# A change to a kernel

A Trainium2 kernel in raw Bass. Each change is traced through the code before it is run; then its result is given, and at the end why.

## The inputs

From the reference program:

~~~python
D_MODEL = 1024
BATCH = 1
SEQ = 128
DEPTH = 2
DEC_BATCH = 1
DEC_SEQ = 256
PAST_LEN = 128
GRID_W = 64
N_EVEN = (DEPTH + 1) // 2
N_ODD = DEPTH // 2
EPS = 1e-6
GN_EPS = 64e-5
ROPE_BASE = 10000.0
Q_BLOCK = 128
H_A = 4
DK_A = 64
DV_A = 128
ALPHA_RANK = 16
GATE_NORM = 16.0
CHUNK = 64
H_B = 8
N_B = 64
W_LORA = 64
A_LORA = 64
G_LORA = 128
H_C = 8
Q_RANK = 256
KV_RANK = 128
NOPE_C = 64
ROPE_C = 32
DV_C = 64
H_D = 4
DH_D = 64
DV_D = 128
N_EXPERTS = 16
N_GROUPS = 4
EXPERTS_PER_GROUP = N_EXPERTS // N_GROUPS
TOP_K = 2
D_FF_EXPERT = 512
MIX_WIDTH = H_A * DV_A + H_B * N_B
EVEN_SPLITS = (H_A * DK_A, H_A * DK_A, H_A * DV_A, H_A * DV_A, 2 * ALPHA_RANK,
               H_B * N_B, H_B * N_B, H_B * N_B, 2 * W_LORA, 2 * A_LORA, G_LORA)
ODD_SPLITS = (Q_RANK, KV_RANK, ROPE_C, H_D * 2 * DH_D, H_D * 2 * DH_D, H_D * DV_D)
EVEN_COLS = sum(EVEN_SPLITS)
ODD_COLS = sum(ODD_SPLITS)
kernel_name = 'hybrid_diffusion_prefix_trunk_step'
~~~

The reference program's inputs, by name, type and shape:

~~~text
x_prompt: float32 [1, 128, 1024]
x_sample: float32 [1, 256, 1024]
state_gla: float32 [1, 1, 2, 4, 64, 128]
state_rwkv: float32 [1, 1, 2, 8, 64, 64]
cache_mla_ckv: float32 [1, 1, 128, 128]
cache_mla_krope: float32 [1, 1, 128, 32]
cache_diff_k: float32 [1, 1, 4, 2, 128, 64]
cache_diff_v: float32 [1, 1, 4, 128, 128]
c: float32 [1, 1024]
c_ctx: float32 [1024]
norm_g: float32 [2, 2, 1024]
w_mod: float32 [2, 1024, 6144]
b_mod: float32 [2, 6144]
ev_w_in: float32 [1, 1024, 3488]
gla_a_up: float32 [1, 2, 16, 256]
gla_a_b: float32 [1, 2, 256]
gla_o_g: float32 [1, 128]
rw_w0: float32 [1, 2, 512]
rw_w2: float32 [1, 2, 64, 512]
rw_a0: float32 [1, 2, 512]
rw_a2: float32 [1, 2, 64, 512]
rw_g2: float32 [1, 128, 512]
rw_kk: float32 [1, 512]
rw_ka: float32 [1, 512]
rw_rk: float32 [1, 8, 64]
rw_gn_g: float32 [1, 512]
rw_gn_b: float32 [1, 512]
ev_w_out: float32 [1, 1024, 1024]
od_w_in: float32 [1, 1024, 1952]
mla_qa_g: float32 [1, 256]
mla_q_up: float32 [1, 256, 768]
mla_kva_g: float32 [1, 128]
mla_kv_up: float32 [1, 128, 1024]
mla_qn_g: float32 [1, 96]
mla_kn_g: float32 [1, 96]
diff_qn_g: float32 [1, 64]
diff_kn_g: float32 [1, 64]
diff_lam: float32 [1, 4, 64]
diff_subln_g: float32 [1, 128]
od_w_out: float32 [1, 1024, 1024]
moe_w_router: float32 [1024, 16]
moe_b_router: float32 [16]
moe_w_gate: float32 [2, 16, 1024, 512]
moe_w_up: float32 [2, 16, 1024, 512]
moe_w_down: float32 [2, 16, 512, 1024]
~~~

## The kernel

This version passes the check below. Parts that the changes do not touch are left out, as marked.

~~~python
import math
from contextlib import ExitStack
import concourse.bass as bass
from concourse import mybir
F32 = mybir.dt.float32
I32 = mybir.dt.int32
ALU = mybir.AluOpType
ACT = mybir.ActivationFunctionType
AX = mybir.AxisListType
P = 128
D = 1024
KD = D // P
TILES = 3
NTOK = TILES * P
CH = 64
EPS = 1e-6
GN_EPS = 64e-5
NE = 16
FF = 512
# ... lines 20 to 22 left out
EWL, EAA, EGL, EAL, EKB, ER, EQ, EK_, EVB, EV, EG, EVEN = 0, 128, 256, 384, 416, 928, 1440, 1696, 1952, 2464, 2976, 3488
OCQ, OCKV, OKR, OQD, OKD, OVD, ODD = 0, 256, 384, 416, 928, 1440, 1952
RW = math.exp(-0.5)
# ... lines 26 to 37 left out
GRP = 32
# ... lines 39 to 44 left out
FS = 384
# ... lines 46 to 74 left out
def build(nc, io, known):
    seen = {}
    count = {"pe": 0, "act": 0, "dve": 0, "pool": 0}
    with ExitStack() as ctx:
        def sb(name, cols, rows=P):
            return ctx.enter_context(nc.sbuf_tensor(name, [rows, cols], F32))
        sems = {}
        def sem(name):
            if name not in sems:
                sems[name] = ctx.enter_context(nc.semaphore(name))
            return sems[name]
        for e in count:
            sem(e)
        def tick(engine, *name):
            count[engine] += 1
            if name:
                seen[name] = (engine, count[engine])
            return sem(engine), 1
        def when(*name):
            engine, value = known.get(name, ("pe", 1)) if known is not None else ("pe", 1)
            if known and name not in known:
                raise KeyError(name)
            return sem(engine), value
# ... lines 98 to 105 left out
        PB = ctx.enter_context(nc.psum_tensor("PB", [P, 8, 512], F32))
# ... lines 107 to 115 left out
        small = sb("small", 256)
# ... lines 117 to 125 left out
        def C(name, lo=0, n=None):
            s, w = _C[name]
            return cst[:, s + lo:s + (w if n is None else lo + n)]
# ... lines 129 to 138 left out
        ident = C("ident")
# ... lines 140 to 148 left out
        E = take(2 * EVEN).rearrange("p (t n) -> p t n", t=2)
        rowsE = take(NROW_E)
        oG = take(2 * 512).rearrange("p (t n) -> p t n", t=2)
        yR = take(2 * 512).rearrange("p (t n) -> p t n", t=2)
        kkn = take(2 * 512).rearrange("p (t n) -> p t n", t=2)
        loT = take(2 * 512).rearrange("p (t j n) -> p t j n", t=2, j=4)
# ... lines 155 to 160 left out
        TQ = take(4 * 512)
        TT = TQ.rearrange("p (j a n) -> p j a n", j=4, a=4)
        RH, UU, WW = [TQ[:, 512 * n:512 * n + 512].rearrange("p (h n) -> p h n", h=8) for n in range(3)]
# ... lines 164 to 169 left out
        aup = take(512)
        w2 = take(512)
        a2 = take(512)
        tmpE = take(512), take(512)
        gla_gain = take(128)
        rw_gains = gate[:, 3 * D:4 * D]
        g2w = gate[:, 2 * D:2 * D + 512]
# ... lines 177 to 183 stand in the diff
        GT = spare[:, 1792:2304].rearrange("p (a h n) -> p a h n", a=2, h=4)
        att = spare[:, 2304:2560].rearrange("p (h n) -> p h n", h=4)
# ... lines 186 to 241 left out
        def R(rows, name, lo=0, n=None):
            s, w = _R[name]
            return rows[:, s + lo:s + (w if n is None else lo + n)]
        EARLY_MODS = 4
        mods_unit = {(0, 0): (0, 4), (0, 1): (0, 5), (1, 0): (0, 6), (1, 1): (0, 7), (1, 2): (0, 8), (1, 3): (0, 9)}
# ... lines 247 to 257 left out
        first, three = len(stream), EARLY_MODS + 7
# ... lines 259 to 286 left out
        half = NE // 2
# ... lines 288 to 303 left out
        units = [[(0, 0), (0, 1)], [(0, 0), (1, 1), (1, 0), (0, 1)]]
        block = ctx.enter_context(nc.Block())
        @block.sync
        def _(sp):
# ... lines 308 to 322 left out
            def experts(l):
# ... lines 324 to 340 left out
                sp.wait_ge(*when("rows", l))
# ... lines 342 to 346 left out
                with sp.If(n_extra > 0):
# ... lines 348 to 350 left out
                    with sp.Fori(0, NX) as i:
# ... lines 352 to 354 left out
                        sp.dma_start(xb[0:CAP, 0, :], Xd[bass.ds(i * CAP + XROW, CAP), :]).then_inc(X["rows"][0][0], 16)
# ... lines 356 to 364 left out
            for t in range(TILES):
                sp.dma_start(xv[:, t, :], io["x"][t]).then_inc(sem("ld_x"), 16)
            load(*stream[1])
            sp.dma_start(cst[:, :], io["consts"]).then_inc(sem("ld_const"), 16)
# ... lines 369 to 375 left out
            for t in range(TILES):
                sp.wait_ge(*when("x_moe", 1, t))
                sp.dma_start(io["y"][t], xv[:, t, :]).then_inc(sem("st_y"), 16)
            sp.wait_ge(sem("st_y"), TILES * 16)
        @block.gpsimd
        def _(pool):
            def dma(dst, src, name):
                pool.dma_start(dst, src).then_inc(sem(name), 16)
            dma(cols[:, :], io["cols"], "ld_cols")
            nc.gpsimd.memset(aup, 0.0).then_inc(*tick("pool", "aup0"))
            nc.gpsimd.memset(SG, 0.0).then_inc(*tick("pool", "SG0"))
            nc.gpsimd.memset(SR, 0.0).then_inc(*tick("pool", "SR0"))
# ... lines 388 to 394 stand in the diff
            dma(a2, io["rw_a2"], "ld_even")
            dma(g2w, io["rw_g2"], "ld_gain")
            dma(rw_gains, io["rows_gain"][0:1024].partition_broadcast(P), "ld_gain")
            dma(gla_gain, io["rows_gain"][1024:1152].partition_broadcast(P), "ld_gain")
# ... lines 399 to 402 left out
            def level_blocks(g, n, q, v, lvl):
# ... lines 404 to 413 left out
                if v == 1:
# ... lines 415 to 417 left out
                    nc.gpsimd.tensor_tensor(XT, bc(C("eye"), 1, 4), XT, ALU.subtract).then_inc(*tick("pool", "XT", *w, 0))
# ... lines 419 to 423 left out
            def gla_kept(g, n, d, step):
# ... lines 425 to 427 left out
                else:
                    pool.wait_ge(*when("g_dec", g, n))
# ... lines 430 to 433 left out
            def prep(g, n, a, name, i):
                pool.wait_ge(*when(name, g, n))
                k = tok[n % 2]
                rows = kkn[:, i, :] if a == 0 else E[:, i, ER:ER + 512]
                mul(k[:, a, :], k[:, a, :], rows, "tok" + name, g, n)
# ... lines 439 to 520 left out
        def _(pe):
            reader = [None] * 8
            def claim(b, *name):
                if reader[b] is not None:
                    pe.wait_ge(*when(*reader[b]))
                reader[b] = name
            def mm(out, lhsT, rhs, start=True, stop=True, **k):
                return nc.tensor.matmul(out, lhsT, rhs, start=start, stop=stop, **k)
# ... lines 529 to 533 left out
            def mod_rows(l, n, h, bank):
                w = slot[where[("modr", l, n)]]
                if h == 0:
                    chunk_landed("modr", l, n)
                    claim(bank, "mrow", l, n)
                for j in range(4):
                    ins = mm(PB[32 * j:32 * j + 32, bank, :], scTv[:, 4 * h + j, :], w[:, 4 * h + j, :], h == 0, h == 1)
                if h == 1:
                    ins.then_inc(*tick("pe", "modr", l, n))
            def mod_columns(l, n, bank, b, at=0):
                pe.wait_ge(*when("mrow", l, n))
                if at == 0:
                    claim(bank, "modT", l, n)
                reader[bank] = ("modT", l, n)
                for j in range(4):
                    ins = mm(PB[:, bank, at + 2 * j:at + 2 * j + 2], mrow[:, b, 128 * j:128 * j + 128], C("fold"))
                ins.then_inc(*tick("pe", "modp", l, n))
            def spread_gates(l, s, ns=range(4)):
                for n in ns:
# ... lines 553 to 555 left out
                    mm(PB[:, bank, :], C("ones"), diag[s][:, n, :]).then_inc(*tick("pe", "spread", l, s, n))
# ... lines 557 to 656 left out
            def gla_rates(g, i):
                pe.wait_ge(*when("loT", g, i))
# ... lines 659 to 662 left out
            def gla_sums(g, n):
                i, d = units[g][n]
                inc, rest = (C("le"), C("gt")) if d == 0 else (C("ge"), C("lt"))
                la = LA[:, i, 256 * d:256 * d + 256]
                pe.wait_ge(*when("la", g, i))
                claim(7, "g_exp", g, n)
                mm(PB[:, 7, 0:256], inc, la)
                mm(PB[:, 7, 256:512], rest, la).then_inc(*tick("pe", "gcum", g, n))
# ... lines 671 to 682 stand in the diff
                claim(7, "GT", g, n)
                for a in range(2):
                    for h in range(4):
                        ins = both(lambda c, r: mm(PB[r, 7, 256 * a + 64 * h:256 * a + 64 * h + 64], tg[r, a, 64 * h:64 * h + 64],
# ... lines 687 to 694 left out
            def gla_add(g, n, step):
                i, d = units[g][n]
                r = slice(64, 128) if (step, 1 - step)[d] else slice(0, 64)
                if step == 0:
                    pe.wait_ge(*when("gend", g, n))
                claim(7, "gS", g, n, step)
                for h in range(4):
                    for e in range(2):
                        ins = mm(PB[64 * e:64 * e + 64, 7, 128 * h:128 * h + 128], tg[r, 2, 64 * h:64 * h + 64],
                                 E[r, i, EV + 128 * h:EV + 128 * h + 128])
                ins.then_inc(*tick("pe", "gu", g, n, step))
            def gla_read(g, n, step):
                i, d = units[g][n]
                r = slice(64, 128) if (step, 1 - step)[d] else slice(0, 64)
                if step == 0:
                    pe.wait_ge(*when("gatt", g, n))
                    claim(6, "gout", g, n)
                    for h in range(4):
                        both(lambda c, r: mm(PB[r, 6, 128 * h:128 * h + 128], att[r, h, :], E[r, i, EV + 128 * h:EV + 128 * h + 128],
                                             h == 0, False, skip_group_check=True))
                else:
                    pe.wait_ge(*when("gS", g, n, 0))
                for h in range(4):
                    ins = mm(PB[r, 6, 128 * h:128 * h + 128], GT[r, 0, h, :], SG[r, d, h, :], False, h == 3, skip_group_check=True)
                ins.then_inc(*tick("pe", "gr", g, n, step))
            def both(op):
                for c in range(2):
                    ins = op(c, slice(64 * c, 64 * c + 64))
                return ins
# ... lines 724 to 738 stand in the diff
                claim(banks[0], "e_exc", *u)
                mm(PB[:, banks[0], :], exc, lw).then_inc(*tick("pe", "sum_exc", *u))
                claim(banks[1], "e_dec", *u)
                mm(PB[:, banks[1], :], inc, lw).then_inc(*tick("pe", "sum_inc", *u))
            def turns(g, n):
# ... lines 744 to 747 left out
                for j in range(4):
                    claim(TURN[j], "TT", g, n, j)
                    for a in range(4):
                        ins = tp(PB[:, TURN[j], 128 * a:128 * a + 128], k[:, a, 128 * j:128 * j + 128])
                    ins.then_inc(*tick("pe", "tT", g, n, j))
            def gram(g, n):
# ... lines 754 to 760 stand in the diff
                        T = TT[:, 2 * q + jj, :, :]
                        for a in range(2):
                            for b in range(2):
                                k = slice(64 * b, 64 * b + 64)
# ... lines 765 to 778 stand in the diff
                                               right[r, 4 * q + m, :]))
# ... lines 780 to 782 left out
            def masked(h, a, ar):
                at = 256 * (h // 2 % 2) + 128 * a + 64 * ar
                return G4[:, 2 * (h // 4) + h % 2, at:at + 64]
            def levels(g, n, last):
                i, d = units[g][n]
                def between(q):
# ... lines 789 to 808 stand in the diff
                        gla_att(g, n)
                        gla_add(g, n, 0)
                        if not last:
# ... lines 812 to 823 stand in the diff
                        pe.wait_ge(*when("XT", g, n, q, v - 1))
# ... lines 825 to 830 left out
            def solve(g, n):
                i, d = units[g][n]
                k = tok[n % 2]
                for q in range(2):
# ... lines 835 to 841 left out
                    pe.wait_ge(*when("RH", g, n))
                    claim(4 + q, "U", g, n, q)
                    product(4 + q, 0, q, XT8, RH).then_inc(*tick("pe", "uu", g, n, q))
                claim(2, "S", g, n, 1)
                claim(3, "Y", g, n)
                for h in range(8):
                    both(lambda c, r: mm(PB[64 - 64 * c:128 - 64 * c, 2, 64 * h:64 * h + 64], k[r, 3, 64 * h:64 * h + 64],
# ... lines 849 to 858 stand in the diff
                    for h in range(4 * q, 4 * q + 4):
                        both(lambda c, r: mm(PB[r, 1, 64 * h:64 * h + 64], WW[r, place(h), :], k[r, 2, 64 * h:64 * h + 64]))
# ... lines 861 to 867 stand in the diff
                        both(lambda c, r: mm(PB[64 - 64 * c:128 - 64 * c, 2, 64 * h:64 * h + 64], k[r, 2, 64 * h:64 * h + 64],
# ... lines 869 to 875 stand in the diff
                r = slice(64 * c, 64 * c + 64)
# ... lines 877 to 887 left out
                out.then_inc(*tick("pe", "yy", g, n, step))
# ... lines 889 to 893 left out
            def even_gate(g, i, bank, *reads):
                pe.wait_ge(sem("ld_gain"), 48)
                claim(bank, *reads)
                mm(PB[:, bank, :], loT[:, i, 2, :], g2w).then_inc(*tick("pe", "gm", g, i))
# ... lines 898 to 935 left out
            def rows_T(L, i, c, b):
                pe.wait_ge(*loads_of(L, L["rows"][0][b], L["rows"][1], i, c))
# ... lines 938 to 943 left out
            def strips(bank, stat, cap, w, lo, hi, start, stop):
                rows = [stat[:, GRP * s:GRP * s + GRP] for s in range(cap // GRP)]
# ... lines 946 to 954 left out
            def gate_up(L, i, c, b, cap):
# ... lines 956 to 959 left out
                first = FS if cap == CAP else FF // 2
# ... lines 961 to 993 left out
            def experts(l):
                L = base_loop[l]
                def banks_free(*banks):
                    for b in banks:
                        if reader[b] is not None:
                            pe.wait_ge(*when(*reader[b]))
# ... lines 1000 to 1079 left out
            def attend():
                units = [(t, m) for t in range(TILES) for m in range(16)]
# ... lines 1082 to 1179 left out
            for g, tiles in enumerate(((0,), (1, 2))):
                for t in tiles:
                    for b in range(2):
                        pe.wait_ge(*when("hT", 0, 0, t, b))
                def ahead(n):
# ... lines 1185 to 1191 stand in the diff
                    if n == 1:
                        for i in range(len(tiles)):
# ... lines 1194 to 1222 left out
                for n in range(len(units[g])):
                    last = n + 1 == len(units[g])
# ... lines 1225 to 1254 left out
        def _(act):
# ... lines 1256 to 1258 left out
            def fn(out, in_, f, *name, **k):
                step(nc.scalar.activation(out, in_, f, **k), *name)
# ... lines 1261 to 1291 left out
            def modulated(l, s, tiles=range(TILES)):
                for t in tiles:
                    act.wait_ge(*when("xnT", l, s, t, 1))
                    cond = 0 if t == 0 else 1
                    for k in range(4, 8):
                        fn(hTv[:, k, t * P:(t + 1) * P], PB[:, 7, 128 * (k - 4):128 * (k - 4) + 128], ACT.Identity,
                           *(("hT", l, s, t, 1) if k == 7 else ()), scale=mulAv[:, l, s, k, cond:cond + 1],
                           bias=modTv[:, l, 24 * s + k, cond:cond + 1])
# ... lines 1300 to 1383 left out
            def mod_row(l, n, bank, b):
                act.wait_ge(*when("modr", l, n))
                fn(mrow[:, b, :], PB[:, bank, :], ACT.Copy, "mrow", l, n)
# ... lines 1387 to 1393 left out
            def gla_sums(g, n):
                s = 1.0 / 16
                act.wait_ge(*when("gcum", g, n))
                if n:
                    act.wait_ge(*when("gu", g, n - 1, 1))
                fn(tg[:, 0, :], PB[:, 7, 0:256], ACT.Exp, scale=s, bias=C("bias", 7, 1))
                fn(tg[:, 1, :], PB[:, 7, 0:256], ACT.Exp, scale=-s)
                fn(tg[:, 2, :], PB[:, 7, 256:512], ACT.Exp, "g_exp", g, n, scale=s)
            def totals(g, n):
# ... lines 1403 to 1412 stand in the diff
                    act.wait_ge(*when("gr", g, n - 1, 1))
                fn(GT.rearrange("p a h n -> p (a h n)"), PB[:, 7, :], ACT.Copy, "GT", g, n)
            def prep(g, n, part, banks):
                u, k, d = (g, n), tok[n % 2], units[g][n][1]
                if part == 0:
                    act.wait_ge(*when("zw", *u))
                    if n:
                        act.wait_ge(*when("totals", g, n - 1))
                    fn(tmpE[0], PB[:, banks[0], :], ACT.Tanh, "lw", *u, scale=0.5)
                    act.wait_ge(*when("za", *u))
                    if n:
                        act.wait_ge(*when("tokm", g, n - 1))
                    fn(tmpE[1], PB[:, banks[1], :], ACT.Tanh, "aa", *u, scale=0.5)
                elif part == 1:
                    act.wait_ge(*when("sum_exc", *u))
                    if n > 1:
                        act.wait_ge(*when("uu", g, n - 2, 1))
                    fn(k[:, 0, :], PB[:, banks[0], :], ACT.Exp, "e_exc", *u, scale=-RW / 2, bias=C("bias", 3 * d, 1))
                    act.wait_ge(*when("sum_inc", *u))
                    fn(k[:, 1, :], PB[:, banks[1], :], ACT.Exp, "e_inc", *u, scale=-RW / 2, bias=C("bias", 3 * d + 2, 1))
                else:
                    act.wait_ge(*when("rates", *u))
                    fn(tmpE[1], PB[:, banks[1], :], ACT.Exp, "e_dec", *u, scale=RW / 2, bias=C("bias", 3 * d + 1, 1))
            def turns(g, n):
                for j in (0, 2):
                    act.wait_ge(*when("tT", g, n, j))
                    fn(TT[:, j, :, :].rearrange("p a n -> p (a n)"), PB[:, TURN[j], :], ACT.Copy, "TT", g, n, j)
# ... lines 1440 to 1458 stand in the diff
                            silu_gate(1, 0)
# ... lines 1460 to 1462 left out
                    if v == 4 and not last:
# ... lines 1464 to 1473 stand in the diff
            def gla_root(g, i):
# ... lines 1475 to 1478 left out
            def rows_copy(L, i, c, b):
                act.wait_ge(*steps_of(L, "xT_p", i, c))
                act.wait_ge(*steps_of(L, "gu", i, c - L["k"]))
                nc.scalar.activation(xT[:, b, 0:4 * CAP], PB[:, 0, 0:4 * CAP], ACT.Copy).then_inc(L["S"]["xT_a"], 1)
# ... lines 1483 to 1487 left out
            def store(L, i, c, b, row, cap):
# ... lines 1489 to 1491 left out
                nc.scalar.activation(yb[:, b, 0:n], PB[:, 6, 0:n], ACT.Copy).then_inc(L["S"]["y_a"], 1)
                act.wait_ge(*steps_of(L, "y_a", i, c))
                act.wait_ge(*steps_of(L, "y_v", i, c))
                act.dma_start(Yd[row, 0:2 * n], yb[0:cap, b, 0:2 * n]).then_inc(L["stores"][0][b], 16)
# ... lines 1496 to 1503 left out
            def experts(l):
                L = base_loop[l]
                rows_copy(L, None, 0, 0)
                nc.scalar.activation(xT[:, 0, 4 * CAP:8 * CAP], PB[:, 1, 0:4 * CAP], ACT.Copy).then_inc(L["S"]["xT_v"], 1)
# ... lines 1508 to 1553 left out
            for g, tiles in enumerate(((0,), (1, 2))):
# ... lines 1555 to 1586 left out
                    gla_rates(g, i)
                if g == 0:
# ... lines 1589 to 1598 stand in the diff
                end("act", f"units{g}")
            act.wait_ge(*when("gm", 1, 0))
# ... lines 1601 to 1605 left out
            for l in range(2):
                if l == 1:
# ... lines 1608 to 1619 left out
                    for u in range(16, 48):
# ... lines 1621 to 1632 left out
                        scale = (96 if m < 8 else 64) ** -0.5
                        fn(prob[:, u % 2, 0:n], PB[:, SCORES[u % 4], 0:n], ACT.Exp, "prob", u,
                           bias=small[:, 64 + u % 4:65 + u % 4], scale=scale, accum_out=small[:, 240 + u % 4:241 + u % 4])
# ... lines 1636 to 1668 left out
        def _(dve):
# ... lines 1670 to 1673 left out
            def tt(out, a, b, op, *name):
                step(V.tensor_tensor(out, a, b, op), *name)
# ... lines 1676 to 1680 left out
            def cp(out, a, *name):
                step(V.tensor_copy(out, a), *name)
# ... lines 1683 to 1689 left out
            def mod_chunk(l, n, bank, at=0):
                dve.wait_ge(*when("modp", l, n))
                tt(modTv[:, l, 4 * n:4 * n + 4, :], PB[:, bank, at:at + 8].rearrange("p (j c) -> p j c", c=2),
                   bc(cols[:, COL_BM + 48 * l + 4 * n:COL_BM + 48 * l + 4 * n + 4], 2, 2), ALU.add, "modT", l, n)
                for s in range(2):
                    if n == 6 * s + 3:
                        ng = bc(cols[:, COL_NG + 8 * (2 * l + s):COL_NG + 8 * (2 * l + s) + 8], 2, 2)
                        stt(mulAv[:, l, s, :, :], modTv[:, l, 24 * s + 8:24 * s + 16, :], 1.0, ng, ALU.add, ALU.mult,
                            "mulA", l, s)
# ... lines 1699 to 1769 left out
            def gla_state(g, n, step):
                d = units[g][n][1]
                dve.wait_ge(*when("kept", g, n, step))
                dve.wait_ge(*when("gu", g, n, step))
                if step:
                    dve.wait_ge(*when("gr", g, n, 1))
# ... lines 1776 to 1788 stand in the diff
                if part == 0:
                    dve.wait_ge(*when("aa", *u))
                    if n > 1:
                        dve.wait_ge(*when("ms", g, n - 2, 0))
                    stt(k[:, 2, :], tmpE[1], 1.0, kkn[:, i, :], ALU.add, ALU.mult)
                elif part == 1:
                    stt(k[:, 3, :], tmpE[1], -1.0, R(rowsE, "rw_ka"), ALU.add, ALU.mult, "rates", *u)
                elif part == 2:
                    stt(k[:, 3, :], k[:, 3, :], 2.0, E[:, i, EKB:EKB + 512], ALU.add, ALU.mult)
                elif part == 3:
                    dve.wait_ge(*when("e_dec", *u))
                    tt(k[:, 2, :], k[:, 2, :], tmpE[1], ALU.mult)
                    tt(k[:, 3, :], k[:, 3, :], tmpE[1], ALU.mult, "tokm", *u)
                else:
                    dve.wait_ge(*when("e_exc", *u))
                    tt(k[:, 0, :], k[:, 0, :], kkn[:, i, :], ALU.mult, "toke_exc", *u)
                    dve.wait_ge(*when("e_inc", *u))
                    tt(k[:, 1, :], k[:, 1, :], E[:, i, ER:ER + 512], ALU.mult, "toke_inc", *u)
            def turns(g, n):
                for j in (1, 3):
                    dve.wait_ge(*when("tT", g, n, j))
                    cp(TT[:, j, :, :].rearrange("p a n -> p (a n)"), PB[:, TURN[j], :], "TT", g, n, j)
            def gram(g, n):
# ... lines 1812 to 1827 stand in the diff
                for v in range(1, 6):
                    if v == 4:
                        gla_att(g, n)
                    for q in range(2):
# ... lines 1832 to 1835 left out
                               ALU.subtract, "X", g, n, q, v)
                        dve.wait_ge(*when("dxt", g, n, q, v))
# ... lines 1838 to 1844 stand in the diff
                        if v == 1:
# ... lines 1846 to 1851 left out
                            rwkv_scaled(1, 1, tmpE[1])
# ... lines 1853 to 1862 stand in the diff
                i, d = units[g][n]
                c = (step, 1 - step)[d]
                r = slice(64 - 64 * c, 128 - 64 * c)
                new = SM if step == 0 else SR
# ... lines 1867 to 1878 stand in the diff
                red(v, h8(tmp, 4))
                ts(v, v, 1.0 / 128, EPS, ALU.mult, ALU.add, "var", "og", g, i)
# ... lines 1881 to 1946 left out
            def route(l):
# ... lines 1948 to 1952 left out
                rank, f0, f1, gw, row, ge = w(48), w(48), w(48), w(48), w(48), w(48)
# ... lines 1954 to 1985 left out
                place = v16(PB[:, 3, 0:48])
# ... lines 1987 to 2039 left out
                V.tensor_copy(xT[:, b, 4 * CAP:8 * CAP], PB[:, 1, 0:4 * CAP]).then_inc(L["S"]["xT_v"], 1)
# ... lines 2041 to 2044 left out
                V.tensor_tensor(hid[:, b, 0:n], sil[:, b, 0:n], PB[:, 4 + b, 0:n], ALU.mult).then_inc(L["S"]["hid"], 1)
# ... lines 2046 to 2048 left out
                V.tensor_copy(hidT[:, b, 0:KF * cap], PB[:, 0, 0:KF * cap]).then_inc(L["S"]["hT_v"], 1)
# ... lines 2050 to 2053 left out
                V.tensor_copy(yb[:, b, n:2 * n], PB[:, 7, 0:n]).then_inc(L["S"]["y_v"], 1)
# ... lines 2055 to 2307 left out
            for g, tiles in enumerate(((0,), (1, 2))):
                if g == 0:
                    step(V.memset(loT[32:64, :, 3, :], 1.0))
# ... lines 2311 to 2317 stand in the diff
                    if g and n == 0:
# ... lines 2319 to 2347 left out
                first = [i not in [k for k, d in units[g][:n]] for n, (i, d) in enumerate(units[g])]
                for n in range(len(units[g])):
                    turns(g, n)
                    if n:
# ... lines 2352 to 2361 stand in the diff
                    dve.wait_ge(*when("state_out_p"))
                    cp(stg, PB[:, 0, :].rearrange("p (h n) -> p h n", h=8), "state_out")
                    cp(small[:, 72:73], small[:, 70:71], "state_out_T")
# ... lines 2365 to 2395 left out
def constants():
# ... lines 2397 to 2409 left out
    row, col = np.arange(P)[:, None] % CH, np.arange(CH)[None, :]
# ... lines 2411 to 2431 left out
    for kind, dim in (("c", 32), ("d", 64)):
        half = dim // 2
# ... lines 2434 to 2443 left out
def layout(i):
# ... lines 2445 to 2453 left out
    a["x"] = np.concatenate([i["x_prompt"].reshape(1, P, D), i["x_sample"].reshape(2, P, D)], 0)
    cc = np.stack([column(i["c_ctx"]), column(i["c"][0])], 2).reshape(P, 16)
    a["cols"] = np.concatenate([cc, column(i["norm_g"].reshape(-1)), column(i["b_mod"].reshape(-1))], 1)
# ... lines 2457 to 2462 stand in the diff
        for m, n in enumerate(("moe_w_gate", "moe_w_up")):
            a[f"w_moe{l}{m}"] = i[n][l].reshape(NE, KD, P, FF).transpose(0, 2, 1, 3).reshape(NE, P, CHUNK)
# ... lines 2465 to 2471 stand in the diff
    a["b_router"] = i["moe_b_router"]
# ... lines 2473 to 2479 stand in the diff
    a["mla_q_up"] = i["mla_q_up"][0]
    a["mla_kv_up"] = i["mla_kv_up"][0]
# ... lines 2482 to 2486 left out
def program(nc, shapes, known):
    io = {n: nc.dram_tensor(f"in_{n}", s, F32, kind="ExternalInput").ap() for n, s in shapes.items()}
    for n, s in _OUTS.items():
        io[n] = nc.dram_tensor(f"out_{n}", s, F32, kind="ExternalOutput").ap()
# ... lines 2491 to 2506 left out
~~~

## The check

Each version is built for the chip and then run in the instruction-level simulator with its race detector on. The run must end, and the outputs must be finite and agree with the reference within bounds. A version can fail by a data race, a semaphore race, a deadlock, NaN or inf, wrong values, a read of memory that it has not written, or a refusal by the build. The simulator fills memory that was never written with NaN and refuses most reads of bytes that still belong to an earlier tile.

## Change 1, to the kernel above

~~~diff
--- before.py
+++ after.py
@@ -177,7 +177,8 @@
         stg = G4[:, 0, :].rearrange("p (h n) -> p h n", h=8)
         def place(h):
             return 4 * (h // 4) + 2 * (h % 2) + h // 2 % 2
-        BIAS, TURN = 33, (0, 1, 4, 5)
+        TURN = (0, 1, 4, 5)
+        BIAS = [(33, 65), (64, 34)]
         spare = ring[:, 2 * CHUNK:3 * CHUNK]
         LA = spare[:, 0:1024].rearrange("p (t n) -> p t n", t=2)
         tg = spare[:, 1024:1792].rearrange("p (a n) -> p a n", a=3)
@@ -388,7 +389,8 @@
             pool.wait_ge(w_land[where["modr", 0, 2]], landed["modr", 0, 2])
             dma(rowsE, io["rows_even"].partition_broadcast(P), "ld_even")
             pool.wait_ge(*when("aup0"))
-            dma(aup[32:37, :], io["rows_bias"], "ld_even")
+            dma(aup[32:35, :], io["rows_bias"][0:3], "ld_even")
+            dma(aup[64:66, :], io["rows_bias"][3:5], "ld_even")
             for d in range(2):
                 dma(aup[16 * d:16 * d + 16, 256 * d:256 * d + 256], io["gla_a_up"][d], "ld_even")
             dma(w2, io["rw_w2"], "ld_even")
@@ -671,12 +673,13 @@
             def totals(g, n):
                 i, d = units[g][n]
                 la, lw = LA[:, i, 256 * d:256 * d + 256], tmpE[0]
-                claim(6, "e_wc", g, n)
+                pe.wait_ge(*when("la", g, i))
+                claim(1, "e_wc", g, n)
                 for h in range(8):
-                    both(lambda c, r: mm(PB[64 - 64 * c:128 - 64 * c, 6, 16 + h:17 + h], lw[r, 64 * h:64 * h + 64], C("ones")[r, 0:1]))
+                    both(lambda c, r: mm(PB[64 - 64 * c:128 - 64 * c, 1, 16 + h:17 + h], lw[r, 64 * h:64 * h + 64], C("ones")[r, 0:1]))
                 for h in range(4):
                     for e in range(2):
-                        ins = mm(PB[64 * e:64 * e + 64, 6, 2 * h:2 * h + 2], la[:, 64 * h:64 * h + 64], C("half"))
+                        ins = mm(PB[64 * e:64 * e + 64, 1, 2 * h:2 * h + 2], la[:, 64 * h:64 * h + 64], C("half"))
                 ins.then_inc(*tick("pe", "totals", g, n))
             def gla_turn(g, n):
                 pe.wait_ge(*when("gqk", g, n))
@@ -724,15 +727,18 @@
             def prep(g, n, part, banks):
                 i, d = units[g][n]
                 u = (g, n)
-                r = slice(64 * d, 64 * d + 64)
                 inc, exc = (C("le"), C("lt")) if d == 0 else (C("ge"), C("gt"))
                 if part == 0:
                     pe.wait_ge(*when("loT", g, i))
-                    for m, (w, bank) in enumerate(((w2, banks[0]), (a2, banks[1]))):
-                        claim(bank, ("lw", "aa")[m], *u)
-                        row = BIAS + 2 * m + d
-                        mm(PB[:, bank, :], ident[:, row:row + 1].broadcast_to([P, P]), aup, True, False)
-                        mm(PB[:, bank, :], loT[r, i, m, :], w[r, :], False, True).then_inc(*tick("pe", ("zw", "za")[m], *u))
+                    claim(banks[0], "lw", *u)
+                    claim(banks[1], "aa", *u)
+                    rows = [slice(64 * d, 64 * d + 64), slice(64 - 64 * d, 128 - 64 * d)]
+                    for m, bank in enumerate(banks):
+                        row = BIAS[d][m]
+                        mm(PB[:, bank, :], ident[rows[m], row:row + 1].broadcast_to([64, P]), aup[rows[m], :], True, False)
+                    for m, (w, bank) in enumerate(zip((w2, a2), banks)):
+                        mm(PB[:, bank, :], loT[rows[m], i, m, :], w[rows[m], :], False, True)\
+                            .then_inc(*tick("pe", ("zw", "za")[m], *u))
                     return
                 lw = tmpE[0]
                 pe.wait_ge(*when("lw", *u))
@@ -754,7 +760,9 @@
                 for q in range(2):
                     for j in (2 * q, 2 * q + 1):
                         pe.wait_ge(*when("TT", g, n, j))
-                    first, low = ((6, 0), (4, 2))[q]
+                    if q:
+                        gram_low(g, n)
+                    first = (6, 4)[q]
                     for b in range(2):
                         claim(first + b, "G", g, n, q)
                     for jj in range(2):
@@ -765,14 +773,15 @@
                                 ins = both(lambda c, r: mm(PB[r, first + b, 256 * jj + 128 * a:256 * jj + 128 * a + 128],
                                                            T[k, 2 + a, r], T[k, 0:2, r]))
                     ins.then_inc(*tick("pe", "gram", g, n, q))
+            def gram_low(g, n):
+                for b in range(2):
+                    claim(2 + b, "L0", g, n, 1)
+                for j in range(4):
+                    T = TT[:, j, :, :]
                     for b in range(2):
-                        claim(low + b, "L0", g, n, q)
-                    for jj in range(2):
-                        T = TT[:, 2 * q + jj, :, :]
-                        for b in range(2):
-                            k = slice(64 * b, 64 * b + 64)
-                            ins = both(lambda c, r: mm(PB[r, low + b, 64 * jj:64 * jj + 64], T[k, 0, r], T[k, 2, r]))
-                    ins.then_inc(*tick("pe", "gramL", g, n, q))
+                        k = slice(64 * b, 64 * b + 64)
+                        ins = both(lambda c, r: mm(PB[r, 2 + b, 64 * j:64 * j + 64], T[k, 0, r], T[k, 2, r]))
+                ins.then_inc(*tick("pe", "gramL", g, n))
             def product(bank, at, q, left, right):
                 for m in range(4):
                     ins = both(lambda c, r: mm(PB[r, bank, at + 64 * m:at + 64 * m + 64], left[r, 4 * q + m, :],
@@ -789,20 +798,15 @@
                     if q == 0:
                         for p in range(2):
                             pe.wait_ge(*when("G", g, n, p))
-                        claim(6, "RH", g, n)
+                        claim(2, "RH", g, n)
                         for h in range(8):
-                            ins = both(lambda c, r: mm(PB[r, 6, 64 * place(h):64 * place(h) + 64], masked(h, 1, 0)[r, :],
+                            ins = both(lambda c, r: mm(PB[r, 2, 64 * place(h):64 * place(h) + 64], masked(h, 1, 0)[r, :],
                                                        values(i, h)[r, :]))
                         ins.then_inc(*tick("pe", "rh", g, n))
-                        gla_sums(g, n)
-                        for h in range(2):
-                            mod_rows(*mods_unit[g, n], h, 2)
-                    if q == 1:
-                        totals(g, n)
+                    if q == 1 and not last:
+                        prep(g, n + 1, 0, (2, 3))
                     if q == 2:
-                        mod_columns(*mods_unit[g, n], 3, 0)
-                        if not last:
-                            prep(g, n + 1, 0, (2, 3))
+                        mod_columns(*mods_unit[g, n], 6, 0)
                     if q == 3:
                         gla_turn(g, n)
                     if q == 5:
@@ -812,12 +816,17 @@
                             prep(g, n + 1, 1, (2, 3))
                     if q == 7:
                         gla_read(g, n, 0)
+                totals(g, n)
+                mod_rows(*mods_unit[g, n], 0, 6)
                 for v in range(1, 6):
                     for q in range(2):
                         pe.wait_ge(*when("X", g, n, q, v - 1))
                         pe.wait_ge(*when("LJ", g, n, q, v))
                         claim(q, "T1", g, n, q, v)
                         product(q, 0, q, LJ8, X8).then_inc(*tick("pe", "t1", g, n, q, v))
+                        if (v, q) == (1, 0):
+                            mod_rows(*mods_unit[g, n], 1, 6)
+                            gla_sums(g, n)
                     between(2 * v - 2)
                     for q in range(2):
                         pe.wait_ge(*when("T1", g, n, q, v))
@@ -849,10 +858,12 @@
                                          values(i, h)[r, :], h == 0, False, skip_group_check=True))
                     both(lambda c, r: mm(PB[r, 3, 64 * h:64 * h + 64], masked(h, 1, 1)[r, :], values(i, h)[r, :], h == 0, False,
                                          skip_group_check=True))
+                gla_add(g, n, 1)
                 claim(0, "QT", g, n)
                 for h in range(8):
                     both(lambda c, r: mm(PB[r, 0, 64 * h:64 * h + 64], k[r, 1, 64 * h:64 * h + 64], ident[r, r], h == 0, False,
                                          skip_group_check=True))
+                gla_read(g, n, 1)
                 claim(1, "MT", g, n)
                 for q in range(2):
                     pe.wait_ge(*when("W", g, n, q))
@@ -861,7 +872,6 @@
                         ins = both(lambda c, r: mm(PB[r, 0, 64 * h:64 * h + 64], WW[r, place(h), :], masked(h, 0, 1)[r, :], False,
                                                    h == 7, skip_group_check=True))
                 ins.then_inc(*tick("pe", "maps", g, n))
-                gla_add(g, n, 1)
                 for q in range(2):
                     pe.wait_ge(*when("U", g, n, q))
                     for h in range(4 * q, 4 * q + 4):
@@ -869,7 +879,6 @@
                                              UU[r, place(h), :], False, False, skip_group_check=True))
                         both(lambda c, r: mm(PB[r, 3, 64 * h:64 * h + 64], masked(h, 0, 1)[r, :], UU[r, place(h), :], False, False,
                                              skip_group_check=True))
-                gla_read(g, n, 1)
             def chain(g, n, step):
                 i, d = units[g][n]
                 c = (step, 1 - step)[d]
@@ -1185,7 +1194,7 @@
                     if (g, n) == (0, 0):
                         norm(0, 0, (1, 2))
                     if (g, n) == (0, 3):
-                        pe.wait_ge(sem("ld_even"), 16 * 6)
+                        pe.wait_ge(sem("ld_even"), 16 * 7)
                     if g and n == 1:
                         even_mixed_T(0, 0, 0)
                         mods_beside(n)
@@ -1403,10 +1412,10 @@
                 act.wait_ge(*when("totals", g, n))
                 if n:
                     act.wait_ge(*when("kept", g, n - 1, 1))
-                fn(small[:, 16:24], PB[:, 6, 0:8], ACT.Exp, "g_dec", g, n, scale=1.0 / 16)
+                fn(small[:, 16:24], PB[:, 1, 0:8], ACT.Exp, "g_dec", g, n, scale=1.0 / 16)
                 if n:
                     act.wait_ge(*when("S", g, n - 1, 1))
-                fn(small[:, 32:40], PB[:, 6, 16:24], ACT.Exp, "e_wc", g, n, scale=-RW / 2, bias=C("bias", 6, 1))
+                fn(small[:, 32:40], PB[:, 1, 16:24], ACT.Exp, "e_wc", g, n, scale=-RW / 2, bias=C("bias", 6, 1))
             def gla_turn(g, n):
                 act.wait_ge(*when("gT", g, n))
                 if n:
@@ -1440,19 +1449,18 @@
             def set_of(ap, q):
                 return ap[:, 4 * q:4 * q + 4, :].rearrange("p h n -> p (h n)")
             def levels(g, n, last):
+                totals(g, n)
                 for v in range(1, 6):
                     for q in range(2):
                         act.wait_ge(*when("t1", g, n, q, v))
                         fn(set_of(T18, q), PB[:, q, 0:256], ACT.Copy, "T1", g, n, q, v)
                     if v == 1:
                         act.wait_ge(*when("rh", g, n))
-                        fn(RH.rearrange("p h n -> p (h n)"), PB[:, 6, :], ACT.Copy, "RH", g, n, scale=-1.0)
+                        fn(RH.rearrange("p h n -> p (h n)"), PB[:, 2, :], ACT.Copy, "RH", g, n, scale=-1.0)
+                        mod_row(*mods_unit[g, n], 6, 0)
                         gla_sums(g, n)
-                        mod_row(*mods_unit[g, n], 2, 0)
-                    if v == 2:
-                        totals(g, n)
-                        if not last:
-                            prep(g, n + 1, 0, (2, 3))
+                    if v == 2 and not last:
+                        prep(g, n + 1, 0, (2, 3))
                     if v == 3:
                         gla_turn(g, n)
                         if g and last:
@@ -1464,10 +1472,16 @@
                         prep(g, n + 1, 1, (2, 3))
                     if v == 5 and not last:
                         prep(g, n + 1, 2, (2, 3))
-            def solve(g, n):
+            def chain_out(g, n):
+                act.wait_ge(*when("yy", g, n, 1))
+                fn(yR[:, units[g][n][0], :], PB[:, 3, :], ACT.Copy, "Y", g, n)
+            def solve(g, n, first):
                 for q in range(2):
                     act.wait_ge(*when("ww", g, n, q))
                     fn(set_of(WW, q), PB[:, q, 0:256], ACT.Copy, "W", g, n, q, scale=-1.0)
+                if first[n]:
+                    act.wait_ge(*when("gr", g, n, 1))
+                    fn(oG[:, units[g][n][0], :], PB[:, 6, :], ACT.Copy, "gout", g, n)
                 act.wait_ge(*when("maps", g, n))
                 fn(QT.rearrange("p h n -> p (h n)"), PB[:, 0, :], ACT.Copy, "QT", g, n)
             known_n = {"norm": TILES, "kk": 8, "oy": 8, "dd": 4}
@@ -1589,10 +1603,13 @@
                     act.wait_ge(*when("zeros"))
                     act.dma_start(Xd.rearrange("(b p) d -> p b d", p=80), bc(zeros[0:80, :], 1, ROWS // 80))\
                         .then_inc(sem("xd_zero"), 16)
+                first = [i not in [k for k, d in units[g][:n]] for n, (i, d) in enumerate(units[g])]
                 for n in range(len(units[g])):
                     turns(g, n)
+                    if n and first[n - 1]:
+                        chain_out(g, n - 1)
                     levels(g, n, n + 1 == len(units[g]))
-                    solve(g, n)
+                    solve(g, n, first)
                     if g == 0 and n == 0:
                         act.dma_start(Yd[XROW:ROWS, :].rearrange("(b p) d -> p b d", p=CAP), bc(zeros[0:CAP, :], 1, NX))\
                             .then_inc(sem("xd_zero"), 16)
@@ -1776,13 +1793,10 @@
                 else:
                     dve.wait_ge(*when("gr", g, n, 0))
                 tt(SG[:, d, :, :], kept, PB[:, 7, :].rearrange("p (h n) -> p h n", h=4), ALU.add, "gS", g, n, step)
-            def gla_out(g, n, first):
+            def gla_out(g, n):
                 i = units[g][n][0]
                 dve.wait_ge(*when("gr", g, n, 1))
-                if first:
-                    cp(oG[:, i, :], PB[:, 6, :], "gout", g, n)
-                else:
-                    tt(oG[:, i, :], oG[:, i, :], PB[:, 6, :], ALU.add, "gout", g, n)
+                tt(oG[:, i, :], oG[:, i, :], PB[:, 6, :], ALU.add, "gout", g, n)
             def prep(g, n, part):
                 i, d = units[g][n]
                 u, k = (g, n), tok[n % 2]
@@ -1812,16 +1826,16 @@
                 d = units[g][n][1]
                 tri, lvl_t = (C("tri0"), C("lvl1")) if d == 0 else (C("tri1"), C("lvl0"))
                 for q in range(2):
-                    first, low = ((6, 0), (4, 2))[q]
+                    first = (6, 4)[q]
                     dve.wait_ge(*when("gram", g, n, q))
                     for b in range(2):
                         tt(G4[:, 2 * q + b, :].rearrange("p (x n) -> p x n", x=4),
                            PB[:, first + b, :].rearrange("p (x n) -> p x n", x=4), bc(tri, 1, 4), ALU.mult,
                            *(("G", g, n, q) if b else ()))
-                    dve.wait_ge(*when("gramL", g, n, q))
+                    dve.wait_ge(*when("gramL", g, n))
                     X = X8[:, 4 * q:4 * q + 4, :]
                     tt(X.rearrange("p (b j) n -> p b j n", b=2),
-                       PB[:, low:low + 2, 0:128].rearrange("p b (j n) -> p b j n", j=2),
+                       PB[:, 2:4, 128 * q:128 * q + 128].rearrange("p b (j n) -> p b j n", j=2),
                        bc(bc(lvl_t[:, 0:64], 1, 2), 1, 2), ALU.mult, "L0", g, n, q)
                     tt(X, bc(C("eye"), 1, 4), X, ALU.subtract, "X", g, n, q, 0)
             def levels(g, n, last):
@@ -1838,7 +1852,7 @@
                         tt(XT8[:, m4, :], XT8[:, m4, :], PB[:, 4 + q, 0:256].rearrange("p (h n) -> p h n", h=4),
                            ALU.subtract, "XT", g, n, q, v)
                     if v == 1:
-                        mod_chunk(*mods_unit[g, n], 3)
+                        mod_chunk(*mods_unit[g, n], 6)
                     if v > 2 and not last:
                         prep(g, n + 1, v - 3)
                     if g and last:
@@ -1853,10 +1867,13 @@
                 gla_state(g, n, 0)
                 if not last:
                     prep(g, n + 1, 3)
-            def solve(g, n):
+            def solve(g, n, first):
                 for q in range(2):
                     dve.wait_ge(*when("uu", g, n, q))
                     cp(UU[:, 4 * q:4 * q + 4, :].rearrange("p h n -> p (h n)"), PB[:, 4 + q, 0:256], "U", g, n, q)
+                gla_state(g, n, 1)
+                if not first:
+                    gla_out(g, n)
                 dve.wait_ge(*when("maps", g, n))
                 tt(MT, bc(C("eye"), 1, 8), PB[:, 1, :].rearrange("p (h n) -> p h n", h=8), ALU.add, "MT", g, n)
             def chain(g, n, step, first):
@@ -1867,12 +1884,9 @@
                 wc = small[:, 32:40]
                 dve.wait_ge(*when("ms", g, n, step))
                 tt(new[r, :, :], PB[r, 2, :].rearrange("p (h n) -> p h n", h=8), bc(wc[r, :], 2, 64), ALU.mult, "S", g, n, step)
-                if step:
+                if step and not first:
                     dve.wait_ge(*when("yy", g, n, 1))
-                    if first:
-                        cp(yR[:, i, :], PB[:, 3, :], "Y", g, n)
-                    else:
-                        tt(yR[:, i, :], yR[:, i, :], PB[:, 3, :], ALU.add, "Y", g, n)
+                    tt(yR[:, i, :], yR[:, i, :], PB[:, 3, :], ALU.add, "Y", g, n)
             def gla_squares(g, i, tmp):
                 o, v = oG[:, i, :], small[:, 40:44]
                 tt(tmp, o, o, ALU.mult)
@@ -2311,7 +2325,7 @@
                 def ahead(n):
                     if (g, n) == (0, 0):
                         modulated(0, 0, (1, 2))
-                        dve.wait_ge(sem("ld_even"), 16 * 6)
+                        dve.wait_ge(sem("ld_even"), 16 * 7)
                     if g and n in (1, 2, 3):
                         for ln in mods_chunk[n - 1]:
                             mod_chunk(*ln, {1: 4, 2: 4, 3: 7}[n])
@@ -2352,10 +2366,8 @@
                         chain(g, n - 1, 1, first[n - 1])
                     gram(g, n)
                     levels(g, n, n + 1 == len(units[g]))
-                    solve(g, n)
+                    solve(g, n, first[n])
                     chain(g, n, 0, first[n])
-                    gla_state(g, n, 1)
-                    gla_out(g, n, first[n])
                 chain(g, n, 1, first[n])
                 end("dve", f"units{g}")
                 if g == 0:
@@ -2457,6 +2469,7 @@
     a["w_mod"] = np.stack([blocks(i["w_mod"][l]) for l in range(2)])
     q, k, v, g, al, r, kb, vb, wl, aa, gl = np.split(i["ev_w_in"][0], np.cumsum(
         [256, 256, 512, 512, 32, 512, 512, 512, 128, 128]), 1)
+    aa = np.concatenate([aa[:, 64:], aa[:, :64]], 1)
     ev_in = np.concatenate([wl, aa, gl, al, kb, r, q, k, vb, v, g], 1)
     a["w_mix"] = np.concatenate([blocks(w) for w in (ev_in, i["ev_w_out"][0], i["od_w_in"][0], i["od_w_out"][0])])
     for l in range(2):
@@ -2465,7 +2478,8 @@
         a[f"w_moe{l}2"] = i["moe_w_down"][l].reshape(NE, KF, P, D).transpose(0, 2, 1, 3).reshape(NE, P, CHUNK)
     a["rows_even"] = np.concatenate([i[n].reshape(-1) for n in (
         "rw_kk", "rw_ka", "rw_rk")])
-    a["rows_bias"] = np.concatenate([i[n].reshape(-1, 512) for n in ("gla_a_b", "rw_w0", "rw_a0")])
+    w0, a0 = i["rw_w0"][0], i["rw_a0"][0]
+    a["rows_bias"] = np.concatenate([i["gla_a_b"].reshape(1, 512), w0[0:1], a0[1:2], w0[1:2], a0[0:1]])
     a["rows_gain"] = np.concatenate([i[n].reshape(-1) for n in ("rw_gn_g", "rw_gn_b", "gla_o_g")])
     a["rows_odd"] = np.concatenate([i[n].reshape(-1) for n in (
         "mla_qa_g", "mla_kva_g", "mla_qn_g", "mla_kn_g", "diff_qn_g", "diff_kn_g", "diff_lam", "diff_subln_g")])
@@ -2473,7 +2487,7 @@
     a["w_router"] = i["moe_w_router"].reshape(KD, P, NE).transpose(1, 0, 2).reshape(P, KD * NE)
     a["gla_a_up"] = i["gla_a_up"][0]
     a["rw_w2"] = i["rw_w2"].reshape(P, 512)
-    a["rw_a2"] = i["rw_a2"].reshape(P, 512)
+    a["rw_a2"] = i["rw_a2"][0][::-1].reshape(P, 512)
     a["rw_g2"] = i["rw_g2"][0]
     a["state_gla"] = i["state_gla"][0, 0]
     a["state_rwkv"] = i["state_rwkv"][0, 0]
~~~

### Trace

1. Hunks, in order.
   - `BIAS` becomes row pairs.
   - The bias rows of `aup` load in two DMAs (rows 32:35 and 64:66).
   - PE `totals` moves from bank 6 to bank 1 and gains an `la` wait.
   - PE `prep` part 0 uses half-array bias matmuls and opposite row halves for w and a.
   - `gram` defers all L0 products to `gram_low`, in banks 2 and 3.
   - PE `levels`: RH to bank 2, the mod rows and columns to bank 6, `totals` first, `gla_sums` after the first T1.
   - PE `solve`: `gla_add` and `gla_read` of step 1 come earlier.
   - ACT: bank numbers follow, `totals` comes first, and new `chain_out` and first-pass `gout` copies appear.
   - DVE: matching reads, with `gla_state` and `gla_out` of step 1 inside `solve`.
   - `ld_even` waits become 16*7.
   - Host layout: `aa`, `rw_a2` and `rows_bias` are permuted.

2. Bias rows. `rows_bias` is now [gla_a_b, w0[0], a0[1], w0[1], a0[0]], five rows of 512. Rows 0:3 land in `aup[32:35]` and rows 3:5 in `aup[64:66]`. So 33 = w0[0], 34 = a0[1], 64 = w0[1], 65 = a0[0]. For d=0, `BIAS[0]` = (33, 65) with halves 0:64 and 64:128. For d=1, `BIAS[1]` = (64, 34) with halves 64:128 and 0:64. Every row lies in its half and carries the right direction. The one-hot column of `ident` multiplies other rows by zero, and `memset(aup, 0.0)` with the wait on `aup0` makes them finite.

3. Do the low-rank operands agree? `aa` is swapped in 64-column halves, so loT[0:64] of j=1 holds direction 1. `rw_a2[0][::-1]` puts direction 1 in rows 0:64. d=0 uses `rows[1]` = 64:128, which is direction 0 on both sides. The w side is unswapped and uses `rows[0]` = 64d. The values match.

4. DMA count: rowsE, two bias, two gla_a_up, w2, a2 make 7, so 112 is the full count. Both printed waits use 16*7. The `gla_rates` operand range is left out; row 32 keeps its old content.

5. Is `prep` legal on PE? Bank 2 takes its bias and main product from one row half, bank 3 from the other. The Trainium skill's PSUM page says that two row tiles must not write one bank x quadrant at once; here each bank sees one row tile, and each group starts with start=True in its own bank. `claim(banks[1], "aa")` now precedes zw. In the levels case reader[3] is L0 of unit n, a DVE read already made, so no ACT action after `lw` is needed. The banks for n=0 are chosen in lines left out.

6. `gram`: q=0 claims 6, 7; at q=1 TT 2 and 3 are waited on, then `gram_low` claims 2, 3. Their readers are S(n-1,1) and Y(n-1). It writes columns 64*j for j 0..3; DVE reads 128q:128q+128 split into jj, which is j = 2q+jj. Does DVE stall at q=0 on `gramL`? PE needs only TT 0..3 and the old S and Y before it, all ahead of DVE's `gram`. The claim recorded as L0(q=1) covers q=0, since DVE increments in order.

7. Y now comes from ACT on first passes. ACT order is `turns(n)`, `chain_out(n-1)`, `levels(n)`. It waits yy(n-1,1), issued by PE's chain. That PE chain must precede `gram(n)`; its loop line is left out, but DVE has exactly that order and the bank-2 claim on S(n-1,1) required it already. With units[0], first = [T,F]; with units[1], [T,T,F,F]. The last unit is never first, so no `chain_out` is missing.

8. Is ACT's write of yR ordered before DVE's later add? Y(0,0) is awaited by PE's bank 3 claim in `gram_low(0,1)`; yy(0,1,1) follows and DVE waits on it. For g=1, unit 2 (i=1) adds after ACT's Y(1,1) by the same chain. For oG, `gout` is awaited by the bank 6 claim of the next `gram`, ahead of the later gr. Reuse in g=1: ACT writes oG[0] after gr(1,0,1), itself after gS(1,0,0), which follows earlier DVE reads.

9. `totals` in bank 1: reader[1] is TT(n,1), waited on. ACT reads it before T1; PE's T1 claim of bank 1 waits e_wc. `tmpE[0]` was awaited as lw in `prep` part 1, and LA is covered by the new `la` wait. ACT waits kept(n-1,1) and S(n-1,1): DVE reaches both before `gram(n)`, so neither needs this ACT step. At g=1, n=0 there is no such wait in `totals`; what orders the rewrite of `small` there is in lines left out.

10. Bank 6: G(0) to `mod_rows` h=0, product in bank 0, h=1 accumulates, mrow copy, `mod_columns`, modT. Nothing else writes bank 6 between the halves. The `gout` claim comes later, at q=7. ACT's order T1, T1, RH, mod_row, gla_sums needs t1, rh, modr and gcum, all issued by between(0). mrow is rewritten only after modr, which follows the previous modp in PE order; that page says matmuls complete in program order.

11. Bank 2: L0, RH, then lw(n+1). The claim at q=1 waits RH; ACT copies it in v=1. Bank 7: G(0), g_exp, GT, then gS. No claim is skipped.

12. `solve`: `gla_add(1)` claims bank 7 through gS(n,0), made by DVE at the end of `levels`. `gla_read(1)` waits the same event. ACT does W, W, then waits gr(1); PE's QT claim needs only W(0), so gr arrives. Could DVE's earlier wait on kept(n,1) hang? Printed Pool `prep` waits on ACT's e_exc and e_inc kind of names, not on MT or S. Pool's exact order is left out, and nothing printed closes a cycle. The removed DVE Y and gout copies had waits on yy and gr; both reappear on ACT.

13. Scope: `first` becomes a local of `_(act)`. An earlier use of the outer `first` there would break, but no printed ACT line has one.

14. Weighing: the riskiest new access is ACT's copy to yR and oG followed by DVE's add. The bank 3 and bank 6 claims on Y and gout close it. Values, counts and bank ownership agree. Only left-out lines, Pool's order among them, remain open, so the forecast is a pass.

Verdict before the run: it passes the check (chance of passing: 80 in 100).

### Result

The version passed the check. It also gave the right result on a Trainium2 chip.

## Why change 1 passed

A near version failed with a data race:

~~~text
PsumBankConflict: PSUM bank conflict (core 0): DVE READ(PB) and the earlier PE WRITE(PB) both use PSUM bank 0, partitions 0-31, and nothing orders them: the earlier instruction is PE instruction #201 and engine DVE is only synchronized with PE instructions through #180.
Prior Instruction I-1281 :  PE Matmult out=[dt.float32@PB_set+320:[[4096, 64], [1, 64]]] in=[dt.float32@arena_set+22096:[[27272, 64], [1, 64]], dt.float32@arena_set+21840:[[27272, 64], [1, 64]]] start_tensor_calc=True stop_tensor_calc=True tile_size=(64, 64) tile_position=(0, 0) 
[cut]
~~~

From that version to this one (the hunks that bear on the fault; 5 others are left out):

~~~diff
--- before.py
+++ after.py
@@ -761,5 +761,7 @@
                     for j in (2 * q, 2 * q + 1):
                         pe.wait_ge(*when("TT", g, n, j))
-                    first, low = (6, 4)[q], 256 * q
+                    if q:
+                        gram_low(g, n)
+                    first = (6, 4)[q]
                     for b in range(2):
                         claim(first + b, "G", g, n, q)
@@ -772,14 +774,13 @@
                                                            T[k, 2 + a, r], T[k, 0:2, r]))
                     ins.then_inc(*tick("pe", "gram", g, n, q))
+            def gram_low(g, n):
+                for b in range(2):
+                    claim(2 + b, "L0", g, n, 1)
+                for j in range(4):
+                    T = TT[:, j, :, :]
                     for b in range(2):
-                        if q == 0:
-                            claim(b, "L0", g, n, 0)
-                        reader[b] = ("L0", g, n, q)
-                    for jj in range(2):
-                        T = TT[:, 2 * q + jj, :, :]
-                        for b in range(2):
-                            k = slice(64 * b, 64 * b + 64)
-                            ins = both(lambda c, r: mm(PB[r, b, low + 64 * jj:low + 64 * jj + 64], T[k, 0, r], T[k, 2, r]))
-                    ins.then_inc(*tick("pe", "gramL", g, n, q))
+                        k = slice(64 * b, 64 * b + 64)
+                        ins = both(lambda c, r: mm(PB[r, 2 + b, 64 * j:64 * j + 64], T[k, 0, r], T[k, 2, r]))
+                ins.then_inc(*tick("pe", "gramL", g, n))
             def product(bank, at, q, left, right):
                 for m in range(4):
@@ -1827,5 +1827,5 @@
                 tri, lvl_t = (C("tri0"), C("lvl1")) if d == 0 else (C("tri1"), C("lvl0"))
                 for q in range(2):
-                    first, low = (6, 4)[q], 256 * q
+                    first = (6, 4)[q]
                     dve.wait_ge(*when("gram", g, n, q))
                     for b in range(2):
@@ -1833,8 +1833,8 @@
                            PB[:, first + b, :].rearrange("p (x n) -> p x n", x=4), bc(tri, 1, 4), ALU.mult,
                            *(("G", g, n, q) if b else ()))
-                    dve.wait_ge(*when("gramL", g, n, q))
+                    dve.wait_ge(*when("gramL", g, n))
                     X = X8[:, 4 * q:4 * q + 4, :]
                     tt(X.rearrange("p (b j) n -> p b j n", b=2),
-                       PB[:, 0:2, low:low + 128].rearrange("p b (j n) -> p b j n", j=2),
+                       PB[:, 2:4, 128 * q:128 * q + 128].rearrange("p b (j n) -> p b j n", j=2),
                        bc(bc(lvl_t[:, 0:64], 1, 2), 1, 2), ALU.mult, "L0", g, n, q)
                     tt(X, bc(C("eye"), 1, 4), X, ALU.subtract, "X", g, n, q, 0)
~~~

The easiest place to break is the L0 product that `gram` feeds to DVE. All its writes to banks 2 and 3 now finish under one increment: `gram_low` runs `for j in range(4)`, then `ins.then_inc(*tick("pe", "gramL", g, n))`. DVE runs `dve.wait_ge(*when("gramL", g, n))` before either half's read of `PB[:, 2:4, ...]`. The next writer of bank 2 stops at `claim(2, "RH", g, n)`, which waits for L0 of q=1.

The near version put both halves in banks 0 and 1, with a tick per q. It claimed only `if q == 0`; for q=1 it just set `reader[b] = ("L0", g, n, q)`. So PE could write columns 256 and up while DVE, released by the q=0 tick, read columns 0 to 127.

The message fits. PB offset 320 is bank 0, 256 + 64: q=1, jj=1, b=0. The operand offsets differ by 256, as `T[k, 2, r]` and `T[k, 0, r]` do. The DVE read is not printed in full. The count places it: after the q=0 `gramL` tick PE issues 16 `gram` matmuls for q=1, four L0 matmuls for jj=0, and then this one, 21 in all, and 201 less 21 is 180. So #180 is the q=0 tick, and the bank 0 read that DVE makes after that tick and before its next wait on PE is the q=0 L0 read.

The deciding rule is in the message and in the Trainium skill's PSUM page: two engines must be ordered per bank and quadrant, disjoint columns included. The near version on a chip: not run.

The trace in hindsight. The forecast was right. Step 6 comes nearest to the deciding place: it places `gram_low` and DVE's columns, but never says that one `gramL` tick after all the writes keeps DVE out of a bank still being written. Step 14 names yR and oG as riskiest instead.

False in step 6: "PE needs only TT 0..3 and the old S and Y before it, all ahead of DVE's `gram`". PE also passes `claim(first + b, "G", g, n, q)` on banks 6 and 7 first, and on a first pass Y is ACT's `chain_out`, as step 7 says.

Guesses on left-out lines: PE's loop order in step 7, that lines left out order the rewrite of `small` at g=1, n=0 in step 9, and Pool's order in step 12. The pass shows no report on them for this build, in the simulator; the chip run gave the right result.

To carry over. When partial products are packed into one PSUM bank and another engine reads them in parts, check that the first read waits for the last write to that bank, or that each later write waits for the previous read. Separate columns do not help within one bank and quadrant.
